# Two-layer modulated transformer: LRU mixer, latent attention, gated FFNs, final norm

A Trainium2 kernel in Tile, and a series of changes to it. Each change is traced through the code, then its result is given.

The kernel works on 768 token columns, 512 latent and 256 context, with most of its products split into high and low float32r halves and three matmuls per term. `Stream` loads raw weights into two `raw` slots, splits them into `wh` and `wl` tiles in a window of units, and moves the window on when `done` frees its oldest unit. The LRU mixer follows the token list `STEPS`; `ffn0` computes four hidden tiles plainly and the other eighteen by seven products each, four of them on operand sums that `differences` builds. Modulation products are spread between the other matmuls by `ada_step`, and `ada_until` finishes what is left. Dependencies between tile accesses are tracked from the written order, and a tile waits for a slot of its tag until the earlier holder's last access.

## The kernel

This version passes the check below. Parts that the changes do not touch are left out, as marked.

~~~python
import math
from contextlib import ExitStack
import concourse.bass as bass
import concourse.tile as tile
from concourse import mybir
from concourse.masks import make_identity
from concourse._compat import with_exitstack
F32 = mybir.dt.float32
F32R = mybir.dt.float32r
AF = mybir.ActivationFunctionType
ALU = mybir.AluOpType
AX = mybir.AxisListType
P = 128
D = 1024
KT = D // P
SEQ = 512
CTX = 256
T = SEQ + CTX
NT = T // P
HID = 2816
EPS = 1e-6
HEADS = 8
NOPE = 128
ROPE = 64
SM_SCALE = (NOPE + ROPE) ** -0.5
LAT = slice(0, SEQ)
CTXS = slice(SEQ, T)
PARTS = (LAT, CTXS)
NB_W = 4
NB_RAW = 2
NB_ADA = 2
ENTRY_AT = (12, 6)
START = (
# ... lines 34 to 36 left out
ATTENTION = (
# ... lines 38 to 52 left out
class Stream:
# ... lines 54 to 61 left out
    def load(self, cols, emit):
        self.loads.append([cols, emit, 0])
        return len(self.loads) - 1
    def unit(self, load, n, pieces):
        return self.mixed([(load, dst, src, None, None) for dst, src in pieces])
# ... lines 67 to 71 left out
    def fill(self):
        while self.loaded < min(len(self.loads), self.hold, min(self.raw, default=self.loaded) + NB_RAW):
            cols, emit, _ = self.loads[self.loaded]
            t = self.raw_pool.tile([P, 2048], F32, name=f"raw{self.loaded}", tag="raw")
# ... lines 76 to 78 left out
    def advance(self, limit=1 << 30):
        nc = self.nc
        self.flush()
        while self.split < min(len(self.units), self.base + NB_W + sum(i >= self.base for i in self.more), limit):
            i = self.split
            pool = self.more.get(i, self.w_pool)
            hi = pool.tile([P, 1024], F32R, name=f"wh{i}", tag="wh")
            lo = pool.tile([P, 1024], F32R, name=f"wl{i}", tag="wl")
# ... lines 87 to 95 left out
    def _low(self, i, q):
# ... lines 97 to 102 left out
        if self.loads[load][2] == 0:
            del self.raw[load]
            self.fill()
    def flush(self):
        while self.pending:
            self._low(*self.pending.pop(0))
    def get(self, i):
        if any(j == i for j, _ in self.pending):
            self.flush()
        return self.tiles[i]
    def done(self, i):
        self.freed.add(i)
        while self.base in self.freed:
            self.freed.discard(self.base)
            del self.tiles[self.base]
            self.base += 1
        self.advance()
@with_exitstack
def kernel_body(ctx, tc, x, c, ctx_in, c_ctx, ada_w, ada_b, norm_mix_g, norm_ffn_g, ffn_w_in,
# ... lines 122 to 126 left out
    const = ctx.enter_context(tc.tile_pool(name="const", bufs=1))
    raw_pool = ctx.enter_context(tc.tile_pool(name="raw", bufs=NB_RAW))
    w_pool = ctx.enter_context(tc.tile_pool(name="w", bufs=NB_W))
    big = ctx.enter_context(tc.tile_pool(name="big", bufs=1))
    tmp = ctx.enter_context(tc.tile_pool(name="tmp", bufs=2))
    hstack, adastack = ExitStack(), ExitStack()
    skip = ctx.enter_context(tc.tile_pool(name="skip", bufs=1, side="right")).tile([P, 248], F32, name="skip")
    nc.gpsimd.memset(skip, 0.0)
    hpool = hstack.enter_context(tc.tile_pool(name="h0", bufs=1, side="right"))
    hh = hpool.tile([P, KT, T], F32R, name="hh0")
    hl = hpool.tile([P, KT, T], F32R, name="hl0")
    ada_pool = adastack.enter_context(tc.tile_pool(name="ada", bufs=NB_ADA, side="right"))
    psa = ctx.enter_context(tc.tile_pool(name="psa", bufs=1, space=bass.MemoryType.PSUM))
    psx = ctx.enter_context(tc.tile_pool(name="psx", bufs=1, space=bass.MemoryType.PSUM))
    psstack = []
    def ps_layout(shape=None):
        if psstack:
            psstack.pop()[0].close()
        n, cols = shape
        es = ExitStack()
        psstack.append((es, es.enter_context(tc.tile_pool(name=f"ps{cols}", bufs=n, space=bass.MemoryType.PSUM))))
    ctx.callback(lambda: psstack.pop()[0].close())
    ps_layout((3, 1024))
    def ps_main(name):
        return psstack[0][1].tile([P, 1024], F32, name=name, tag="main")
    def ps_bank(name):
        return psstack[0][1].tile([P, 512], F32, name=name, tag="bank")
    def ps_aux(name):
        return psx.tile([P, 512], F32, name=name, tag="aux")
    ident = const.tile([P, P], F32, name="ident")
    make_identity(nc, ident)
    ones = const.tile([P, P], F32, name="ones")
# ... lines 159 to 161 left out
    xpool = xload.enter_context(tc.tile_pool(name="xload", bufs=1))
    rows_c = xpool.tile([16, P], F32, name="rows_c")
    rows_b = xpool.tile([P, P], F32, name="rows_b")
    rows_d = xpool.tile([101, P], F32, name="rows_d")
    nc.sync.dma_start(rows_c[0:8, :], c.rearrange("o (k p) -> (o k) p", p=P))
    nc.scalar.dma_start(rows_c[8:16, :], c_ctx.rearrange("(k p) -> k p", p=P))
    xtok = xpool.tile([P, NT, D], F32, name="xtok")
# ... lines 169 to 173 left out
    QK = 2
    ada0_tiles = {}
    def ada0_load(q):
        for kq in range(KT // QK):
            t = xpool.tile([P, QK, 2, 256], F32, name=f"ada0_{q}_{kq}", tag="ada0", bufs=8)
# ... lines 179 to 186 left out
    N_ADA = [4 * KT, 14 * KT, 16 * KT]
    ada_tiles = {}
    ada_state = {"loaded": 0, "used": 0, "evac": None, "sums": None, "bufs": NB_ADA}
    def ada_fill(eng=nc.gpsimd):
        while ada_state["loaded"] < min(N_ADA[0], ada_state["used"] + ada_state["bufs"]):
            i = ada_state["loaded"]
            l, ch, k, *half = adas[i]
            if half:
                c0 = ch * D + half[0] * 512
                t = ada_state["pool"].tile([P, 512], F32, name=f"ada{i}", tag="ada", bufs=3)
                eng.dma_start(t, ada_w[l, k * P:(k + 1) * P, c0:c0 + 512])
            else:
                t = ada_pool.tile([P, 1024], F32, name=f"ada{i}", tag="ada")
                eng.dma_start(t, ada_w[l, k * P:(k + 1) * P, ch * D:(ch + 1) * D])
            ada_tiles[i] = t
            ada_state["loaded"] += 1
    nc.gpsimd.dma_start(rows_b[0:96, :], ada_b.rearrange("l (r p) -> (l r) p", p=P))
    nc.gpsimd.dma_start(rows_b[96:112, :], norm_mix_g.rearrange("l (r p) -> (l r) p", p=P))
    nc.gpsimd.dma_start(rows_b[112:128, :], norm_ffn_g.rearrange("l (r p) -> (l r) p", p=P))
    for lo_, hi_, src in (
        (0, 8, final_norm_g.rearrange("(r p) -> r p", p=P)),
# ... lines 208 to 213 left out
    ):
        nc.gpsimd.dma_start(rows_d[lo_:hi_, :], src)
    st = Stream(nc, raw_pool, w_pool)
    def flat(t):
        return t[:, :]
    def std_units(w, col0, ncols, row0=0, kt=KT, ucols=P):
        ln = st.load(kt * ncols, lambda t: nc.sync.dma_start(
            t[:, :kt * ncols].rearrange("p (k n) -> p k n", k=kt),
            w[row0:row0 + kt * P, col0:col0 + ncols].rearrange("(k p) n -> p k n", p=P)))
        ids = []
        for u in range(ncols // ucols):
            dst = lambda t: t[:, :kt * ucols].rearrange("p (k n) -> p k n", k=kt)
            src = lambda t, u=u: t[:, :kt * ncols].rearrange("p (k n) -> p k n", k=kt)[
                :, :, u * ucols:(u + 1) * ucols]
            ids.append(st.unit(ln, kt * ucols, [(dst, src)]))
        return ids
    u_units, gate_units = [None] * 4, [[None] * 2 for _ in range(4)]
    g_units, lo_units = [[None] * 2 for _ in range(4)], [[None] * 2 for _ in range(4)]
    def lru_out_unit(n, half):
        return std_units(lru_w_out[0], half * 512, 512, row0=n * 256, kt=2, ucols=512)[0]
    def lru_gate_unit(n, d):
        def emit(t):
            for g in range(2):
                nc.sync.dma_start(t[:, g * 512:(g + 1) * 512].rearrange("p (k n) -> p k n", k=2),
                                  lru_gate_w[0, d, g, n].rearrange("(k p) n -> p k n", p=P))
        return st.unit(st.load(1024, emit), 1024, [(flat, lambda t: t[:, :1024])])
    STEPS = (
        "g01 a t000 w G01 T000 t001 w e000 T001 a g10 e001 G10 a q000 s000 q001 a t011 t010 w s001 a T010 "
        "e010 T011 e011 u10 q010 w a a s010 q011 c10 u11 w c11 s011 a a w g11 t100 w T100 m0 G11 w a a "
        "t101 e100 T101 e101 q101 g20 q100 G20 w a o00 t110 T110 t111 T111 w a a s101 s100 o01 o02 e111 "
        "o03 o04 o05 o06 q111 e110 w s111 o07 w a u20 c20 a a q110 s110 w w u21 c21 g21 m1 a a t200 G21 "
        "T200 w e200 t201 o10 a o11 T201 o12 o13 e201 w q200 a q201 s201 w s200 a t210 T210 a t211 T211 "
        "e211 w u30 e210 c30 q210 w o14 o15 q211 s210 a a s211 w u31 c31 o16 a w o17 a t301 t300 m2 T300 "
        "e300 T301 e301 a t310 w T310 t311 a e310 T311 o20 o21 a e311 q300 q310 o22 q311 w o23 g30 q301 s300 a "
        "w s310 G30 w o24 s301 o25 g31 s311 G31 o26 w m3 o27 w").split()
    g_units[0][0], = std_units(lru_w_in[0], 0, P)
    u_units[0] = [std_units(lru_w_in[0], D + i * P, P)[0] for i in range(2)]
    for op, *f in STEPS:
        n, *f = map(int, f or "0")
        if op == "u" and f[0] == 0:
            u_units[n] = std_units(lru_w_in[0], D + n * 256, 256)
        elif op == "g":
            g_units[n][f[0]], = std_units(lru_w_in[0], n * 256 + f[0] * P, P)
        elif op == "o" and f[0] % 4 == 0:
            lo_units[n][f[0] // 4] = lru_out_unit(n, f[0] // 4)
        elif op == "t" and gate_units[n][f[0]] is None:
            gate_units[n][f[0]] = lru_gate_unit(n, f[0])
    lo_units[3] = [lru_out_unit(3, i) for i in range(2)]
    HPH = (8, 8, 6)
    ffn_units = [[], []]
    def add_ffn(l):
        h0 = 0
        for nh in HPH:
# ... lines 267 to 272 left out
            for m in range(0, KT, 2):
                outs += std_units(ffn_w_out[l], m * P, 256, row0=h0 * P, kt=nh)
            ffn_units[l].append((ins, outs))
            h0 += nh
    PAIRS0 = (4, 2, 4, 4, 4, 4)
    PLAIN0 = 4
    H2 = T // 2
    ORDER = (1, 5, 6, 2, 7, 3, 4)
# ... lines 281 to 288 left out
    def strassen_units(js):
# ... lines 290 to 299 left out
        def sum4(j):
            a12 = block(st.raw[loads[j]], 1)
            dve.tensor_tensor(a12, a12, temps[j][6], op=ALU.subtract)
        raw_block = {1: 0, 2: 1, 3: 1, 7: 2, 4: 3}
        seq = [(j, p) for j in js for p in ORDER]
        for u in range(0, len(seq), 2):
            pieces = []
            for h, (j, p) in enumerate(seq[u:u + 2]):
# ... lines 308 to 310 left out
                else:
                    src = lambda t, j=j, p=p: temps[j][p]
                pieces.append((loads[j], dst, src, (lambda j=j: sums(j)) if p == 1 else None,
                               (lambda j=j: sum4(j)) if p == 2 else None))
            i = st.mixed(pieces)
            for h, (j, p) in enumerate(seq[u:u + 2]):
                s0_units[j, p] = (i, h, h == len(pieces) - 1)
    def add_ffn0():
        h0 = 0
        for nh in PAIRS0:
            js = list(range(h0, h0 + nh))
            if h0 == 0:
                for j in range(0, PLAIN0, 2):
                    n = min(2, PLAIN0 - j)
                    gu = std_units(ffn_w_in[0], j * P, n * P)
                    uu = std_units(ffn_w_in[0], HID + j * P, n * P)
                    s0_plain.extend(zip(gu, uu))
            if js[max(0, PLAIN0 - h0):]:
                strassen_units(js[max(0, PLAIN0 - h0):])
            uc = 1024 // nh
            outs = []
            for m in range(0, D, 2048 // nh):
                outs += std_units(ffn_w_out[0], m, 2048 // nh, row0=h0 * P, kt=nh, ucols=uc)
            s0_out.append((h0, nh, outs))
            h0 += nh
    add_ffn0()
# ... lines 337 to 372 left out
    cols_b = const.tile([P, P], F32, name="cols_b")
    cols_d = const.tile([P, 101], F32, name="cols_d")
    csil = const.tile([P, KT, 32], F32, name="csil")
    dve.memset(csil, 0.0)
    pick = const.tile([P, 2, 32], F32, name="pick")
# ... lines 378 to 380 left out
    srow = xpool.tile([16, P], F32, name="srow")
    ss6 = const.tile([P, NT], F32, name="ss6")
# ... lines 383 to 389 left out
    mod = const.tile([P, 2, 6, 2, KT], F32, name="mod")
    gm = const.tile([P, 4, 2, KT], F32, name="gm")
# ... lines 392 to 397 left out
    def ada0_step(q, kq):
        if kq == 0:
            ada_ps["q"] = psa.tile([P, 512], F32, name=f"psada0{q}", tag="ada")
# ... lines 401 to 409 left out
    def ada0_evac(q):
        k0, w = PARTS0[q]
        n, r = 64 * w, slice(k0, k0 + w)
        sb = xpool.tile([P, 256], F32, name=f"ada0sb{q}", tag="adasb", bufs=1)
# ... lines 414 to 422 left out
    def ada_evac(wait=False):
        if ada_state["evac"] is None:
            return
        i, l, ch, sb = ada_state["evac"]
        if wait and ada_state["calls"] < 2:
            ada_state["calls"] += 1
            return
# ... lines 430 to 452 left out
    def ada_add():
# ... lines 454 to 457 left out
        if half == 0:
            ada_ps["half"] = psa.tile([P, 512], F32, name=f"psada{i}", tag="ada")
# ... lines 460 to 465 left out
    def ada_copy(i, l, ch, ps):
        sb = ada_state["sb"](i)
        act.activation(sb, ps[:, :256], AF.Copy)
        ada_state["evac"], ada_state["calls"] = (i, l, ch, sb), 0
    def ada_product(i, t, l, ch, k, half=None):
        n = 256 if half is None else 128
        if k == 0 and not half:
            ada_ps[0] = psa.tile([P, 512], F32, name=f"psada{i}", tag="ada")
# ... lines 474 to 479 left out
    def ada_one():
# ... lines 481 to 485 left out
        ada_fill()
    def ada_step(n=1):
        if ada_state["sums"]:
            ada_state["calls"] += 1
            if ada_state["calls"] < 2:
                return
            ada_add()
        else:
            ada_evac(True)
        for _ in range(n):
            if ada_state["used"] < N_ADA[0] and not ada_state["sums"]:
                ada_one()
    def ada_until(l, ch):
        n = sum(1 for a in adas if a[:2] <= (l, ch)) - ada_state["used"]
        for _ in range(n):
            ada_add()
            ada_evac()
            ada_one()
        if n >= 0:
            ada_add()
            ada_evac()
    xT = big.tile([P, KT, T], F32, name="xT")
# ... lines 508 to 520 left out
    def to_cols(rows, n, cols):
        pt = ps_aux(f"pt_{n}")
        pe.transpose(pt[:, :n], rows, ident[:n, :n])
        dve.tensor_copy(cols, pt[:, :n])
    CTXG, LATG = (1, CTXS), (0, LAT)
    HALF0, HALF1 = (0, slice(0, 256)), (0, slice(256, SEQ))
    rst = const.tile([P, NT], F32, name="rst")
    acc = big.tile([P, T], F32, name="acc")
    def tiles_of(s):
        return range(s.start // P, s.stop // P)
    def rstd(ss, dst, n):
        dve.tensor_scalar(dst, ss, 1.0 / n, EPS, op0=ALU.mult, op1=ALU.add)
        act.activation(dst, dst, AF.Sqrt)
        dve.reciprocal(dst, dst)
# ... lines 535 to 542 left out
    def diagonals(s, name):
        dg = tmp.tile([P, T], F32, name=f"dg_{name}", tag="nt")
# ... lines 545 to 547 left out
    def bcast(s, dg, R):
        for i in range(len(tiles_of(s))):
            pe.matmul(R[:, i * P:(i + 1) * P], ones, dg[:, i * P:(i + 1) * P], start=True, stop=True)
    def norm_tile(k, w, l, ch, R, roff, group, hh, hl):
        v, s = group
        n = s.stop - s.start
        t = tmp.tile([P, T], F32, name=f"nt{w}_{k}_{s.start}", tag="nt")
# ... lines 555 to 561 left out
        def __init__(self, w, l, ch, group, hh, hl, name):
            self.a = (w, l, ch)
            self.group, self.h, self.name, self.low = group, (hh, hl), name, None
# ... lines 565 to 568 left out
        def spread(self):
            self.R = ps_aux(f"R_{self.name}")
            bcast(self.group[1], self.dg, self.R)
# ... lines 572 to 598 left out
    def entry(units, na, nb, nk=2, at=ENTRY_AT):
        hh, hl = na.h
        def mm(j, k, g):
            u, ps, off, _ = units[j]
            wh, wl = st.get(u)
            mm3(ps, wk(wh, k), wk(wl, k), hh[:, k], hl[:, k], [g[1]], k == 0, k == KT - 1, off)
        js = [j for j in range(len(units)) if units[j][3]]
        first = [(j, k) for k in range(KT) for j in js[:nk]] + [(j, k) for j in js[nk:] for k in range(KT)]
        for i, (j, k) in enumerate(first):
            mm(j, k, na.group)
            if i == len(first) - 1 - at[0]:
                st.flush()
                nb.stats()
            if i == len(first) - 1 - at[1]:
                nb.spread()
        low = None
        for k in range(KT):
            low, last = norm_tile(k, *nb.a, nb.R, 0, nb.group, hh, hl), low
            if last:
                last()
                if k - 1 < KT - 2:
                    for j in range(len(units)):
                        mm(j, k - 1, nb.group)
        low()
        for j in range(len(units)):
            for k in (KT - 2, KT - 1):
                mm(j, k, nb.group)
    accs = []
    sq_from, last_sq = [None], [None]
    def final_gain(m, s):
        dve.tensor_scalar(xT[:, m, s], xT[:, m, s], fin_g[:, m:m + 1], None, op0=ALU.mult)
    def flush_acc():
        while accs:
            accs.pop(0)()
    def residual(m, ps, l, ch, group, stat):
# ... lines 634 to 637 left out
        if stat:
# ... lines 639 to 643 left out
            else:
# ... lines 645 to 651 left out
                if not at_end:
                    accs.append(lambda: nc.gpsimd.tensor_tensor(acc[:, s], acc[:, s], sq, op=ALU.add))
    def mm3(ps, wh, wl, xh, xl, parts, first, last, off=0):
        for i, (a, b) in enumerate(((wh, xh), (wh, xl), (wl, xh))):
            for s in parts:
                pe.matmul(ps[:, off + s.start:off + s.stop], a, b[:, s],
                          start=first and i == 0, stop=last and i == 2)
    def wk(t, k, n=P):
        return t[:, k * n:(k + 1) * n]
    def prod(ps, unit, xh, xl, parts, kt=KT, off=0, at=None):
        wh, wl = st.get(unit)
        for k in range(kt):
            if at and k in at:
                at[k]()
            mm3(ps, wk(wh, k), wk(wl, k), xh[:, k], xl[:, k], parts, k == 0, k == kt - 1, off)
    SL = [LAT, CTXS]
    Rs = acc
    sp = const.tile([P, 16], F32, name="sp")
    lam = cols_d[:, 80:96]
    t1 = const.tile([P, 16], F32, name="t1")
    t2 = const.tile([P, 16], F32, name="t2")
    t3 = const.tile([P, 16], F32, name="t3")
    m4 = const.tile([P, 16], F32, name="m4")
    p4 = const.tile([P, 16], F32, name="p4")
    m8 = const.tile([P, 16], F32, name="m8")
    gbh = const.tile([P, 32], F32, name="gbh")
# ... lines 678 to 703 left out
    def op_X():
        rstd(ss6, rst, D)
        p0.append(ps_main("R0"))
        for t in range(NT):
            dg = xpool.tile([P, P], F32, name=f"dgx{t}")
            dve.tensor_scalar(dg, ident, rst[:, t:t + 1], None, op0=ALU.mult)
            pe.matmul(p0[0][:, t * P:(t + 1) * P], ones, dg, start=True, stop=True)
    def op_Y():
        act.activation(Rs, p0.pop()[:, :T], AF.Copy)
        p0.extend(ps_main(f"p0_{i}") for i in range(3))
    def op_n(k):
        lows[k] = [norm_tile(k, 0, 0, 0, Rs, g[1].start, g, hh, hl) for g in (LATG, CTXG)]
    def op_l(k):
        for low in lows[k]:
            low()
    def op_p(k, u):
        wh, wl = st.get(first3[u])
        mm3(p0[u], wk(wh, k), wk(wl, k), hh[:, k], hl[:, k], SL, k == 0, k == KT - 1)
    def op_A():
        ada_fill(nc.sync)
        st.hold = len(st.loads)
        st.fill()
# ... lines 726 to 733 left out
    lp = lru.enter_context(tc.tile_pool(name="lru", bufs=1))
    ada_state["sb"] = lambda i: lp.tile([P, 256], F32, name=f"adasb{i}", tag="adasb", bufs=1)
    lt = lambda nm, tag, bufs, dt=F32, sh=T: lp.tile([P, sh] if isinstance(sh, int) else sh, dt,
# ... lines 737 to 746 left out
    def conv_split(y, uh, ul, kk):
        act.activation(uh[:, kk, :], y, AF.Copy)
        dve.tensor_tensor(ul[:, kk, :], y, uh[:, kk, :].bitcast(F32), op=ALU.subtract)
    def lru_out(n, m, mt, group, stat=False):
# ... lines 751 to 760 left out
    def gate(n, d, kk, g, uh, ul):
# ... lines 762 to 766 left out
        tag, bufs = ("gel", 4) if (n, d, g) == (3, 1, 1) else (f"tg{g}", 4 - 2 * g)
        th = lt(f"tg{n}{d}{kk}{g}", tag, bufs)
        gi = (d * 2 + g) * 8 + 2 * n + kk
        act.activation(th, ps[:, :T], AF.Tanh, scale=0.5, bias=gbh[:, gi:gi + 1])
        gs["t", n, d, kk, g] = th
        if kk == g == 1:
            used.append(gate_units[n][d])
    def decay(n, d, kk, y):
        tr, ti = gs["t", n, d, kk, 0], gs["t", n, d, kk, 1]
# ... lines 776 to 780 left out
        else:
            a = tmp.tile([P, T], F32, name=f"a{n}{d}{kk}", tag="nt")
# ... lines 783 to 800 left out
    def gelu_of(n, kk, ps):
        ge = lt(f"gel{n}_{kk}", "gel", 4)
        act.activation(ge, ps[:, :T], AF.Gelu_apprx_tanh)
        gel[n, kk] = ge
        used.append(g_units[n][kk])
    def out_tile_of(n, m, mt):
        ada_until(0, 2)
        lru_out(n, m, mt, None)
        if m % 4 == 3:
            used.append(lo_units[n][m // 4])
    def gated_states(n):
        tag = "m" if n < 3 else "u"
        mts[n] = [lt(f"m{i}{n}", f"{tag}{i}", 1, F32R, [P, 2, T]) for i in "hl"]
        for kk in range(2):
            y = gel[n, kk]
            dve.tensor_tensor(y, gs["t", n, 0, kk, 0], y, op=ALU.mult)
            act.activation(mts[n][0][:, kk, :], y, AF.Copy)
        for kk in range(2):
            dve.tensor_tensor(mts[n][1][:, kk, :], gel[n, kk], mts[n][0][:, kk, :].bitcast(F32),
# ... lines 820 to 822 left out
    def new_block(n):
        uc[n] = [lt(f"u{i}{n}", f"u{i}", 1, F32R, [P, 2, T]) for i in "hl"]
    pss = {}
    def product(op, n, kk):
        pss[op, n, kk] = ps = ps_main(f"{op}{n}_{kk}")
        prod(ps, (u_units if op == "u" else g_units)[n][kk], hh, hl, SL)
    def convolution(n, kk):
# ... lines 830 to 832 left out
        conv_split(ycs[n, kk], *uc[n], kk)
        used.append(u_units[n][kk])
    new_block(0)
    st.low_engine, age = dve, 0
    gelu_of(0, 0, p0[0])
    st.done(used.pop())
    ada_step()
    for kk in range(2):
        ycs[0, kk] = conv(kk, p0[1 + kk])
    for kk in range(2):
        conv_split(ycs[0, kk], *uc[0], kk)
        st.done(u_units[0][kk])
        st.flush()
    for op, *f in STEPS:
        n, *f = map(int, f or "0")
# ... lines 848 to 855 left out
        elif op == "w":
            if used:
                st.done(used.pop(0))
        elif op == "e":
            decay(n, *f, ycs[n, f[1]])
# ... lines 861 to 868 left out
            out_tile_of(n, *f, mts[n])
        else:
            ada_step()
        age = age + 1 if st.pending and op != "w" else 0
        if age == 4:
            st.flush()
    st.low_engine = nc.gpsimd
    for i in used:
        st.done(i)
    ada_until(0, 5)
    for m in range(KT):
        lru_out(3, m, mts[3], CTXG, True)
        if m == 0:
            st.flush()
    na = Norm(2, 0, 3, CTXG, hh, hl, "f0a")
    nb = Norm(2, 0, 3, LATG, hh, hl, "f0b")
    def last_lru(m):
        lru_out(3, m, mts[3], LATG, True)
        if m % 4 == 3:
            st.done(lo_units[3][m // 4])
    st.low_engine = dve
    boundary([lambda m=m: last_lru(m) for m in range(KT)], na, at=(1,2,1))
    lru.close()
    def ffn(l, na, nb, nxt):
# ... lines 893 to 895 left out
        with ExitStack() as es:
            fp = es.enter_context(tc.tile_pool(name=f"ffn{l}", bufs=1))
            sq_from[0] = lambda name: fp.tile([P, T], F32, name=name, tag="sg", bufs=2)
            ada_state["pool"] = fp
            def pair_ps(nm):
                t = ps_main(nm)
                return t, t, SEQ
            for ph, (ins, outs) in enumerate(ffn_units[l]):
                nh = len(ins)
                ah = fp.tile([P, 8, T], F32R, name=f"ah{l}{ph}", tag="ah")
                al = fp.tile([P, 8, T], F32R, name=f"al{l}{ph}", tag="al")
                made = {}
                if ph == 0:
                    u = []
                    for j, i in ((0, 0), (1, 0), (0, 1)):
                        if i == 0:
                            made[j] = [ps_main(f"f{l}{j}g"), None, 0]
                        else:
                            made[j][1:] = made[j][0], SEQ
                        u.append((ins[j][i], made[j][i], i and made[j][2], True))
                    entry(u, na, nb, 2, (10, 5))
                    st.low_engine = dve
                    N_ADA.pop(0)
                for j, (gu, uu) in enumerate(ins):
                    pg, pu, off = made.get(j, (None, None, 0))
                    if pg is None:
                        pg, pu, off = pair_ps(f"f{l}{ph}{j}")
                        prod(pg, gu, hh, hl, sl)
                        ada_step(2)
                        prod(pu, uu, hh, hl, sl, off=off)
                    elif pu is None:
                        pu, off = pg, SEQ
                        prod(pu, uu, hh, hl, sl, off=off)
                    sg = fp.tile([P, T], F32, name=f"sg{l}{ph}{j}", tag="sg", bufs=2)
                    act.activation(sg[:, :n], pg[:, :n], AF.Silu)
                    dve.tensor_tensor(sg[:, :n], sg[:, :n], pu[:, off:off + n], op=ALU.mult)
                    act.activation(ah[:, j, :n], sg[:, :n], AF.Copy)
                    dve.tensor_tensor(al[:, j, :n], sg[:, :n], ah[:, j, :n].bitcast(F32), op=ALU.subtract)
                    st.done(gu)
                    st.done(uu)
                    ada_step(2)
                if ph == 0:
                    ada_until(1, 5)
                lastp = ph == len(ffn_units[l]) - 1
# ... lines 940 to 948 left out
                if lastp:
                    for m in range(4, KT):
                        out_tile(m, (ga,), False)
                        st.flush()
                    st.low_engine = nc.gpsimd
                    boundary([lambda m=m: out_tile(m, (gb,), True) for m in range(4, KT)], nxt)
    def ffn0(na, nb, nxt):
        ga, gb = na.group, nb.group
        with ExitStack() as es:
            fp = es.enter_context(tc.tile_pool(name="ffn0", bufs=1))
            ah = fp.tile([P, 4, T], F32R, name="ah0")
            al = fp.tile([P, 4, T], F32R, name="al0")
            th = [fp.tile([P, 4, H2], F32R, name=f"t{i}h") for i in range(3)] + [hh[:, 0:4, H2:]]
            tl = [fp.tile([P, 4, H2], F32R, name=f"t{i}l") for i in range(3)] + [hl[:, 0:4, H2:]]
            late = [t[:, 2:4, :].rearrange("p a (b n) -> p (a b) n", n=H2) for t in (ah, al)]
            stemp = lambda name: fp.tile([P, 512], F32, name=name, tag="s", bufs=2)
            ptemp = lambda name: fp.tile([P, H2], F32, name=name, tag="p5", bufs=2)
            sums_pool.append(stemp)
            sq_from[0] = stemp
            ada_state["pool"] = adastack.enter_context(tc.tile_pool(name="ada1", bufs=3, side="right"))
            ada_state["sb"] = lambda i: acc[:, 512:T]
            ada_state["bufs"] = 3
            N_ADA.pop(0)
            A, B = slice(0, H2), slice(H2, T)
            ops7 = {1: (0, hh, hl, A), 2: (4, hh, hl, A), 3: (4, hh, hl, B), 4: (0, th[3], tl[3], slice(0, H2))}
            ops7.update({p: (0, th[i], tl[i], slice(0, H2)) for p, i in ((5, 0), (6, 1), (7, 2))})
            def product(p, j, ps, first, last):
                unit, h, _ = s0_units[j, p]
                wh, wl = st.get(unit)
                k0, xh, xl, s = ops7[p]
                for k in range(4):
                    o = h * 512 + k * P
                    for q, (w, x) in enumerate(((wh, xh), (wh, xl), (wl, xh))):
                        pe.matmul(ps, w[:, o:o + P], x[:, k0 + k, s], start=first and k == 0 and q == 0,
                                  stop=last and k == 3 and q == 2, skip_group_check=not first)
            def release(p, j):
                unit, _, last = s0_units[j, p]
                if last:
                    st.done(unit)
            def differences(kp):
                if kp:
                    x = [[stemp(f"x{kp}{i}")[:, :H2] for i in range(2)], [ptemp(f"x{kp}{i}") for i in (2, 3)]]
                else:
                    x = [tmp.tile([P, T], F32, name=f"x{kp}{i}", tag="nt") for i in range(2)]
                    x = [[t[:, A], t[:, B]] for t in x]
                for i in range(2):
                    for y, s in zip(x[i], (A, B)):
                        k = kp + 4 * i
                        dve.tensor_tensor(y, hh[:, k, s].bitcast(F32), hl[:, k, s].bitcast(F32), op=ALU.add)
                (a0, b0), (a1, b1) = x
                dve.tensor_tensor(a0, b0, a0, op=ALU.subtract)
                dve.tensor_tensor(b0, b1, b0, op=ALU.subtract)
                dve.tensor_tensor(b1, b1, a0, op=ALU.subtract)
                dve.tensor_tensor(a1, a1, b1, op=ALU.subtract)
                f = (a0, b1, b0, a1)
                dh, dl = th[:3] + [late[0]], tl[:3] + [late[1]]
                for i in range(4):
                    act.activation(dh[i][:, kp, :], f[i], AF.Copy)
                for i in range(4):
                    dve.tensor_tensor(dl[i][:, kp, :], f[i], dh[i][:, kp, :].bitcast(F32), op=ALU.subtract)
            def split_hidden(i, g):
                act.activation(ah[:, i, :], g, AF.Copy)
                dve.tensor_tensor(al[:, i, :], g, ah[:, i, :].bitcast(F32), op=ALU.subtract)
            def out_tile(c, m, groups, ks, ps=None):
# ... lines 1013 to 1016 left out
                for k in ks:
                    o = k * (1024 // nh) + m % per * P
                    for q, (w, x) in enumerate(((wh, ah), (wh, al), (wl, ah))):
                        for v, s in groups:
                            pe.matmul(ps[v], w[:, o:o + P], x[:, k, s], start=k == 0 and q == 0,
                                      stop=k == nh - 1 and q == 2)
                return ps
            def out_done(c, m):
                per = 8 // s0_out[c][1]
                if m % per == per - 1:
                    st.done(s0_out[c][2][m // per])
            split = []
            on_pe = lambda: ada_state["used"] < 8 * KT
            def pair(j, i, last):
                g = tmp.tile([P, T], F32, name=f"g0{j}", tag="nt")
                p5 = ptemp(f"p5{j}")
                y, z, x = (ps_bank(f"{c}{j}")[:, :H2] for c in "yzx")
                product(1, j, x, True, True)
                act.activation(g[:, A], x, AF.Copy)
                while split:
                    split.pop()()
                release(1, j)
                ada_step()
                product(5, j, z, True, True)
                act.activation(p5, z, AF.Copy)
                release(5, j)
                product(6, j, x, False, True)
                act.activation(g[:, B], x, AF.Copy)
                release(6, j)
                product(2, j, y, True, True)
                dve.tensor_tensor(g[:, A], g[:, A], y, op=ALU.add)
                act.activation(g[:, A], g[:, A], AF.Silu)
                release(2, j)
                if on_pe():
                    ada_step()
                product(7, j, x, False, True)
                dve.tensor_tensor(p5, p5, x, op=ALU.add)
                release(7, j)
# ... lines 1055 to 1058 left out
                product(4, j, x, False, True)
                dve.tensor_tensor(g[:, B], g[:, B], p5, op=ALU.mult)
                dve.tensor_tensor(g[:, A], g[:, A], x, op=ALU.mult)
                if last:
                    split_hidden(i, g)
                else:
                    split.append(lambda: split_hidden(i, g))
                release(4, j)
            def plain(j, pg, pu):
                gu, uu = s0_plain[j]
                if pg is None:
                    pg = ps_main(f"f0{j}g")
                    prod(pg, gu, hh, hl, SL)
                if pu is None:
                    pu = ps_main(f"f0{j}u")
                    prod(pu, uu, hh, hl, SL)
                g = tmp.tile([P, T], F32, name=f"g0{j}", tag="nt")
                act.activation(g, pg[:, :T], AF.Silu)
                dve.tensor_tensor(g, g, pu[:, :T], op=ALU.mult)
                if j < 2:
                    split_hidden(j, g)
                else:
                    split.append(lambda: split_hidden(j, g))
                st.done(gu)
                st.done(uu)
            made = [ps_main(f"f0{j}g") for j in range(2)] + [ps_main("f00u")]
            entry([(s0_plain[0][0], made[0], 0, True), (s0_plain[1][0], made[1], 0, True),
                   (s0_plain[0][1], made[2], 0, True)], na, nb)
            st.low_engine = dve
            plain(0, made[0], made[2])
            differences(0)
            plain(1, made[1], None)
            ada_step()
            differences(1)
            plain(2, None, None)
            ada_step()
            differences(2)
            differences(3)
            plain(3, None, None)
            act.activation(th[3], late[0].bitcast(F32), AF.Copy)
            dve.tensor_copy(tl[3], late[1].bitcast(F32))
            ada_step()
            while split:
                split.pop(0)()
            ps_layout((6, 512))
            for c, (h0, nh, outs) in enumerate(s0_out):
                for j in range(max(h0, PLAIN0), h0 + nh):
                    pair(j, j - h0, j == h0 + nh - 1)
                lastp = c == len(s0_out) - 1
                if lastp:
                    ada_until(1, 4)
                    for m in range(KT):
                        ps = out_tile(c, m, (ga,), range(nh))
                        residual(m, lambda s: ps[1], 0, 5, ga, True)
                        if m == 0:
                            st.flush()
                    st.low_engine = nc.gpsimd
                    def last(m):
                        ps = out_tile(c, m, (gb,), range(nh))
                        residual(m, lambda s: ps[0], 0, 5, gb, True)
                        out_done(c, m)
                    boundary([lambda m=m: last(m) for m in range(KT)], nxt, at=(1, 2, 1))
                    return
                n0 = nh - 1 if c else 2
                three = [out_tile(c, m, (gb, ga), range(n0)) for m in range(3)]
                for m in range(KT):
# ... lines 1125 to 1130 left out
                    out_done(c, m)
                    ada_step(1 if nh < 4 or on_pe() else 2)
    na1 = Norm(1, 1, 0, CTXG, hh, hl, "m1a")
    nb1 = Norm(1, 1, 0, LATG, hh, hl, "m1b")
# ... lines 1135 to 1139 left out
    def mla_mix():
        es = ExitStack()
        mp = es.enter_context(tc.tile_pool(name="mla", bufs=1))
        cosb = mp.tile([P, SEQ], F32, name="cosb", tag="ropeh")
        sinb = mp.tile([P, SEQ], F32, name="sinb", tag="ropel")
        nc.scalar.dma_start(cosb, rope_cos)
        nc.scalar.dma_start(sinb, rope_sin)
        kvh = mp.tile([P, 2, T], F32R, name="kvh")
        kvl = mp.tile([P, 2, T], F32R, name="kvl")
        cqh = mp.tile([P, 3, SEQ], F32R, name="cqh")
        cql = mp.tile([P, 3, SEQ], F32R, name="cql")
        ka = mp.tile([P, T], F32R, name="ka")
        kb = mp.tile([P, T], F32R, name="kb")
        es1 = ExitStack()
        m1 = es1.enter_context(tc.tile_pool(name="mla1", bufs=1))
        ckv = m1.tile([P, 2, T], F32, name="ckv")
        akv = m1.tile([P, T], F32, name="akv")
        aq = acc[:, LAT]
        kro = m1.tile([P, T], F32, name="kro")
        ksh = m1.tile([P, SEQ], F32, name="ksh")
        pA, pB, pC = ps_main("ckv1"), ps_main("ckv0"), ps_main("kr")
        entry([(mla["ckv1"], pA, 0, True), (mla["ckv0"], pB, 0, True), (mla["kr"], pC, 0, True)], na1, nb1)
        st.low_engine = nc.gpsimd
        used = [mla["ckv1"], mla["ckv0"], mla["kr"]]
        op, hp, es2 = [], [], ExitStack()
        pss, dgs, nts, vt, kt_, qt, qr, prs, pth, ot = ({} for _ in range(10))
        cq = [psa.tile([P, 512], F32, name="cq0", tag="ada")]
        small = const.tile([P, 3, 8], F32, name="small")
        swap = [(i + 16) % 32 for i in range(32)]
        def squares(ps, n, accd, first):
            if first:
                act.activation(accd, ps[:, :n], AF.Square)
            else:
                sq = tmp.tile([P, T], F32, name=f"sqm{n}", tag="nt")
                act.activation(sq[:, :n], ps[:, :n], AF.Square)
                dve.tensor_tensor(accd, accd, sq[:, :n], op=ALU.add)
        def split_ps(dh, dl, ps):
            act.activation(dh, ps, AF.Copy)
            dve.tensor_tensor(dl, ps, dh.bitcast(F32), op=ALU.subtract)
        def rope(dst, src, sh, scale):
# ... lines 1180 to 1183 left out
        def lat_rstd(sq, s, n, name):
            col_rstd([sq], s, n, name)
            dgs[name] = diagonals(s, name)
        def norm_high(src, dh, k, n, g0, name, Rp):
            t = nts[name, k] = tmp.tile([P, T], F32, name=f"nl{name}{k}", tag="nt")
            dve.scalar_tensor_tensor(t[:, :n], src, cols_d[:, g0 + k:g0 + k + 1], Rp[:, :n],
                                     op0=ALU.mult, op1=ALU.mult)
            act.activation(dh[:, k, :], t[:, :n], AF.Copy)
        def norm_low(dh, dl, k, n, name):
            dve.tensor_tensor(dl[:, k, :], nts[name, k][:, :n], dh[:, k, :].bitcast(F32), op=ALU.subtract)
# ... lines 1194 to 1205 left out
        def op_y(i):
            squares(cq[i], SEQ, aq, i == 0)
        def op_D():
            lat_rstd(akv, slice(0, T), 256, "kv")
        def op_F():
            pss["F"] = ps_main("Rkv")
            bcast(slice(0, T), dgs["kv"], pss["F"])
        def op_N(k):
            norm_high(ckv[:, k, :], kvh, k, T, 99, "kv", pss["F"])
        def op_M(k):
            norm_low(kvh, kvl, k, T, "kv")
        def op_X():
            act.activation(kro[:, CTXS], pC[:, CTXS], AF.Copy)
            rope(kro[:, LAT], pC[:, LAT], ksh, 1.0)
        def op_Y():
            act.activation(ka, kro, AF.Copy)
            dve.tensor_tensor(kb, kro, ka.bitcast(F32), op=ALU.subtract)
        def op_H():
            hstack.close()
            es1.close()
            op.append(es.enter_context(tc.tile_pool(name="headout", bufs=1)))
            hp.append(es2.enter_context(tc.tile_pool(name="heads", bufs=1)))
        def op_d():
            lat_rstd(aq, LAT, 384, "cq")
# ... lines 1230 to 1233 left out
        def op_n(k):
            norm_high(cq[k], cqh, k, SEQ, 96, "cq", aq)
        def op_m(k):
            norm_low(cqh, cql, k, SEQ, "cq")
# ... lines 1238 to 1245 left out
        def op_K(h):
            kt_[h] = [hp[0].tile([P, T], F32R, name=f"k{c}{h}", tag=f"k{c}", bufs=2) for c in "hl"]
            split_ps(*kt_[h], pss["k", h][:, :T])
# ... lines 1249 to 1260 left out
        def op_V(p, g):
            n = 2 if g else 4
            vt[p, g] = [op[0].tile([P, n, 256], F32R, name=f"v{s}{p}{g}", tag=f"v{s}{g}", bufs=2 - g) for s in "hl"]
# ... lines 1264 to 1277 left out
        def op_Q(h):
            ps = pss["q", h]
            q = qt[h] = [hp[0].tile([P, SEQ], F32R, name=f"q{c}{h}", tag=f"q{c}", bufs=2) for c in "hl"]
# ... lines 1281 to 1289 left out
        def op_R(p):
            xs = nts["r", p] = tmp.tile([P, T], F32, name=f"qx{p}", tag="nt")[:, :SEQ]
            sh = tmp.tile([P, T], F32, name=f"qs{p}", tag="nt")[:, :SEQ]
            rope(xs, pss["r", p][:, :SEQ], sh, SM_SCALE)
        def op_P(h):
# ... lines 1295 to 1297 left out
            q = hp[0].tile([P, SEQ], F32R, name=f"qa{h}", tag="qa", bufs=3)
# ... lines 1299 to 1301 left out
        KC = ((0, 384, 0), (384, 768, 512))
# ... lines 1303 to 1310 left out
        def op_x(h, b):
# ... lines 1312 to 1314 left out
            pr = prs[h, b] = hp[0].tile([P, 2, 384], F32, name=f"p{h}{b}", tag="pr", bufs=2)
# ... lines 1316 to 1318 left out
        def op_z(h, b):
            i = (4 * h + b) % 8
            act.activation(prs[h, b], prs[h, b], AF.Copy, scale=small[:, 1, i:i + 1])
# ... lines 1322 to 1325 left out
        def probs(h, b):
            return (pss["t", h, b][:, :T].rearrange("p (t n) -> p t n", n=P),
                    [x[:, :, b % 2 * P:(b % 2 + 1) * P] for x in pth[h, b // 2]])
        def op_T(h, b):
            if b % 2 == 0:
                pth[h, b // 2] = [hp[0].tile([P, NT, 256], F32R, name=f"pt{c}{h}{b}", tag=f"pt{c}", bufs=1) for c in "hl"]
            pv, (ph, pl) = probs(h, b)
            act.activation(ph, pv, AF.Copy)
        def op_U(h, b):
            pv, (ph, pl) = probs(h, b)
            dve.tensor_tensor(pl, pv, ph.bitcast(F32), op=ALU.subtract)
# ... lines 1337 to 1346 left out
        def op_o(h, half):
            if half == 0 and h < 5:
                ot[h] = [op[0].tile([P, SEQ], F32R, name=f"o{c}{h}", tag=f"o{c}", bufs=5) for c in "hl"]
            elif half == 0 and h == 5:
                ot[h] = [mp.tile([P, SEQ], F32R, name=f"o{c}{h}", tag=f"rope{c}") for c in "hl"]
            elif half == 0 and h == 6:
                t = [op[0].tile([P, 4, 256], F32R, name=f"o{c}{h}", tag=f"v{c}0", bufs=2) for c in "hl"]
# ... lines 1354 to 1366 left out
        def wo_tile(m, group):
            residual(m, wo_product(1, m, (group,)), 1, 2, group, True)
        def op_W(m):
            pss["W", m] = wo_product(0, m, (LATG,))
            uses(mla["wo"][0][m // 2], 2)
        def op_S(m):
            residual(m, pss["W", m], 1, 2, LATG, False)
        def op_w():
            if used:
                st.done(used.pop(0))
# ... lines 1377 to 1386 left out
        sqp = es.enter_context(tc.tile_pool(name="sq", bufs=2))
        sq_from[0] = lambda name: sqp.tile([P, SEQ], F32, name=name, tag="sq")
        more = ctx.enter_context(tc.tile_pool(name="more", bufs=1, side="right"))
# ... lines 1390 to 1397 left out
        hpool = ctx.enter_context(tc.tile_pool(name="h1", bufs=1, side="right"))
        na2.h = nb2.h = (hpool.tile([P, KT, SEQ], F32R, name="hh1"), hpool.tile([P, KT, SEQ], F32R, name="hl1"))
# ... lines 1400 to 1404 left out
    class Final:
        def __init__(self, group, name):
            self.s, self.name = group[1], name
        def stats(self):
            flush_acc()
            col_rstd([acc], self.s, D, self.name)
        def transposes(self, ps, t, k0, k1, src=None):
            for k in range(k0, k1):
                pe.transpose(ps[:, k * P:(k + 1) * P], (xT[:, k] if src is None else src)[:, t * P:(t + 1) * P], ident)
        def spread(self):
            for t in tiles_of(self.s):
                ps = ps_main(f"fin{t}")
                self.transposes(ps, t, 0, KT)
                o = raw_pool.tile([P, 2048], F32, name=f"fo{t}", tag="raw")[:, :D]
                act.activation(o, ps, AF.Copy, scale=rst[:, t:t + 1])
                nc.sync.dma_start(out[0, t * P:(t + 1) * P, :], o)
        def tiles(self, k0, k1):
            pass
        def last(self):
            r = tiles_of(self.s)
            sq = last_sq[0]
            xg = tmp.tile([P, T], F32, name="xg", tag="nt")
# ... lines 1427 to 1433 left out
            os = [raw_pool.tile([P, 2048], F32, name=f"fo{t}", tag="raw") for t in r]
# ... lines 1435 to 1442 left out
_INS = ["x", "c", "ctx", "c_ctx", "ada_w", "ada_b", "norm_mix_g", "norm_ffn_g", "ffn_w_in", "ffn_w_out",
        "lru_w_in", "lru_conv_w", "lru_conv_b", "lru_gate_w", "lru_gate_b", "lru_lambda", "lru_w_out",
        "mla_w_in", "mla_q_norm_g", "mla_kv_norm_g", "mla_w_uq", "mla_w_ukv", "mla_w_o", "final_norm_g"]
_OUTS = [((1, 512, 1024), "float32")]
# ... lines 1447 to 1456 left out
def kernel(**inputs):
# ... lines 1458 to 1466 left out
    for name, a in given.items():
        arrays[f"in_{name}_dram"] = a
        args.append(nc.dram_tensor(f"in_{name}_dram", a.shape, _mybir.dt.from_np(a.dtype), kind="ExternalInput").ap())
    for i, (shape, dtype) in enumerate(_OUTS):
        dt = _mybir.dt.from_np(_np.dtype(dtype))
        args.append(nc.dram_tensor(f"out_{i}_dram", shape, dt, kind="ExternalOutput").ap())
# ... lines 1473 to 1477 left out
~~~

## The check

Each version is built for the chip and then run in the instruction-level simulator with its race detector on. The run must end, and the outputs must be finite and agree with the reference within bounds. A version can fail by a data race (a PSUM bank conflict among them), a semaphore race, a deadlock, NaN or inf, wrong values, a read of memory that it has not written, or a refusal by the build. The simulator fills memory that was never written with NaN and refuses most reads of bytes that still belong to an earlier tile. Tile gives a tile its slot at its first write; tiles of one tag take their slots in the order in which the code first writes them, while other ready work may be reordered; a deadlock over slots is found when the kernel is built.

## Change 1, to the kernel above

~~~diff
--- before.py
+++ after.py
@@ -921,7 +921,6 @@
                     if pg is None:
                         pg, pu, off = pair_ps(f"f{l}{ph}{j}")
                         prod(pg, gu, hh, hl, sl)
-                        ada_step(2)
                         prod(pu, uu, hh, hl, sl, off=off)
                     elif pu is None:
                         pu, off = pg, SEQ
@@ -933,7 +932,9 @@
                     dve.tensor_tensor(al[:, j, :n], sg[:, :n], ah[:, j, :n].bitcast(F32), op=ALU.subtract)
                     st.done(gu)
                     st.done(uu)
-                    ada_step(2)
+                    ada_step()
+                    ada_step()
+                    ada_step()
                 if ph == 0:
                     ada_until(1, 5)
                 lastp = ph == len(ffn_units[l]) - 1
@@ -986,7 +987,7 @@
                 if last:
                     st.done(unit)
             def differences(kp):
-                if kp:
+                if kp == 1:
                     x = [[stemp(f"x{kp}{i}")[:, :H2] for i in range(2)], [ptemp(f"x{kp}{i}") for i in (2, 3)]]
                 else:
                     x = [tmp.tile([P, T], F32, name=f"x{kp}{i}", tag="nt") for i in range(2)]
~~~

The change replaces the two `ada_step(2)` calls per hidden tile in `ffn` with three single `ada_step()` calls after the release of its units, and makes `differences` use `stemp` and `ptemp` only for `kp == 1`. Two things are to be checked: whether each `nt` slot taken by `differences` can be freed by work issued earlier, and whether `ada_until(1, 5)` still completes every pending modulation chunk.

`plain(2, None, None)` takes an `nt` tile for `g` and, since `j < 2` is false, only queues `split_hidden(2, g)`. Tag `nt` of `tmp` has `bufs=2`. `differences(2)` comes next; with `kp == 1` false it asks for two more `nt` tiles. `x[0]` takes the second slot, and `x[1]` needs the slot that `g` holds.

`g` is freed only when `split_hidden(2, g)` has read it. That call writes `ah[:, 2, :]`, which is part of `late[0]`, so it must follow `act.activation(th[3], late[0].bitcast(F32), AF.Copy)`. The copy reads all four rows of `late[0]`, and row 2 is written by `differences(2)` from `a1`, which lies in `x[1]`. `x[0]` cannot go either, because some of its readers combine it with `x[1]`. Three tiles want two slots, and the circle closes.

`ada_until(1, 5)` counts its turns from what `ada_state["used"]` has left, so a different number of earlier steps only changes how many turns it takes. The `nt` tag alone stops the build.

Verdict: it deadlocks.

Result: the version deadlocked.

~~~text
DeadlockException: Deadlock detected!
Tile x21_3621 (needed by I-3624, InstTensorTensor from kernel.py::998) is waiting for a slot of tag 'nt' of pool 'tmp' (bufs=2); all of that tag's slots are held by g02_3604, x20_3620.
Tile raw35_3764 (needed by I-3765, InstDMACopy from kernel.py::286) is waiting for a slot of tag 'raw' of pool 'raw' (bufs=2); all of that tag's slots are held by raw33_3467, raw34_3608.
Tile ada38_3847 (needed by I-3848, InstDMACopy from kernel.py::197) is waiting for a slot of tag 'ada' of pool 'ada1' (bufs=3); all of that tag's slots are held by ada35_3484, ada36_3618, ada37_3777.
If the tiles on a line above must be live at the same time, raise bufs= for their tag or give some of them another tag.
  line 1474, in kernel: with _tile.TileContext(nc) as tc:
~~~

## Change 2, to the kernel above

~~~diff
--- before.py
+++ after.py
@@ -833,7 +833,6 @@
         conv_split(ycs[n, kk], *uc[n], kk)
         used.append(u_units[n][kk])
     new_block(0)
-    st.low_engine, age = dve, 0
     gelu_of(0, 0, p0[0])
     st.done(used.pop())
     ada_step()
@@ -869,10 +868,6 @@
             out_tile_of(n, *f, mts[n])
         else:
             ada_step()
-        age = age + 1 if st.pending and op != "w" else 0
-        if age == 4:
-            st.flush()
-    st.low_engine = nc.gpsimd
     for i in used:
         st.done(i)
     ada_until(0, 5)
~~~

The change removes the switch of `st.low_engine` to `dve` during the LRU steps, its return to `nc.gpsimd`, and the flush of `st.pending` at age four. Two things are to be checked: whether every pending low half is written before a matmul reads its `wl` tile, and whether each `raw` slot is still released in time for the loads that `fill` issues.

`prod` fetches its weights with `wh, wl = st.get(unit)`. `get` calls `self.flush()` when a pending pair has `j == i`, and `flush` sends every pair through `_low`. `done` ends in `self.advance()`, whose first act is also `self.flush()`. A low half left pending is therefore issued ahead of the matmuls that fetch its unit, or at the next `w` step that calls `done`. Both engines can run it: `raw_pool` and `w_pool` are SBUF pools, and the Trainium skill's SBUF page lets every engine read SBUF and all but TensorE write it.

`_low` deletes `self.raw[load]` at count zero and calls `self.fill()` on the spot. `fill` stops at `min(self.raw, default=self.loaded) + NB_RAW`. With loads k and k+1 live the limit is k+2, so load k+2 is issued only after the last read of load k. A later flush delays the load with its reader and never puts it in front.

The age test called no `advance`, and `advance` empties `pending` before it splits, so its loop starts from the same raw tiles. After `STEPS`, `for i in used` drains the rest.

Verdict: it passes the check.

Result: the version passed the check.

## Change 3, on top of change 2

~~~diff
--- before.py
+++ after.py
@@ -1031,7 +1031,6 @@
                 while split:
                     split.pop()()
                 release(1, j)
-                ada_step()
                 product(5, j, z, True, True)
                 act.activation(p5, z, AF.Copy)
                 release(5, j)
@@ -1042,8 +1041,7 @@
                 dve.tensor_tensor(g[:, A], g[:, A], y, op=ALU.add)
                 act.activation(g[:, A], g[:, A], AF.Silu)
                 release(2, j)
-                if on_pe():
-                    ada_step()
+                ada_step()
                 product(7, j, x, False, True)
                 dve.tensor_tensor(p5, p5, x, op=ALU.add)
                 release(7, j)
~~~

The change drops the `ada_step()` after `release(1, j)` in `pair` and makes the one after `release(2, j)` unconditional. Two things are to be checked: whether `ada_until(1, 4)` completes every modulation chunk left over before its values are read, and whether each result held in `acc[:, 512:T]` is consumed before `ada_copy` or `residual` writes those columns again.

`pair` in the version it starts from stepped once after `release(1, j)` and again while `used` was below `8 * KT` = 64; now it steps once. `used` can only lag. In the last group `ada_until(1, 4)` stands before the first `residual` and before `boundary`. It sets `n` to the entries up to `(1, 4)` less `ada_state["used"]`, runs `ada_add()`, `ada_evac()` and `ada_one()` `n` times, then `ada_add()` and `ada_evac()` once more. A lag enlarges `n`, and the remainder is done before the layer 1 norms.

`ada_copy` fills `acc[:, 512:T]`, 256 columns, and sets `calls` to 0. `ada_evac(True)` returns early twice and goes on at the third step. A step in `ffn0` issues at most two products, so at most six follow the copy, while the next chunk has `KT` = 8 row blocks.

Inside `ada_until` an `ada_evac()` without wait precedes every `ada_one()`. Its closing `ada_evac()` precedes `residual`, whose queued add goes into `acc[:, s]`. Each result is taken before its columns are written again.

Verdict: it passes the check.

Result: the version passed the check.

## Change 4, on top of change 2

~~~diff
--- before.py
+++ after.py
@@ -1054,10 +1054,7 @@
                 product(4, j, x, False, True)
                 dve.tensor_tensor(g[:, B], g[:, B], p5, op=ALU.mult)
                 dve.tensor_tensor(g[:, A], g[:, A], x, op=ALU.mult)
-                if last:
-                    split_hidden(i, g)
-                else:
-                    split.append(lambda: split_hidden(i, g))
+                split.append(lambda: split_hidden(i, g))
                 release(4, j)
             def plain(j, pg, pu):
                 gu, uu = s0_plain[j]
@@ -1067,6 +1064,9 @@
                 if pu is None:
                     pu = ps_main(f"f0{j}u")
                     prod(pu, uu, hh, hl, SL)
+                if j == PLAIN0 - 1:
+                    act.activation(th[3], late[0].bitcast(F32), AF.Copy)
+                    dve.tensor_copy(tl[3], late[1].bitcast(F32))
                 g = tmp.tile([P, T], F32, name=f"g0{j}", tag="nt")
                 act.activation(g, pg[:, :T], AF.Silu)
                 dve.tensor_tensor(g, g, pu[:, :T], op=ALU.mult)
~~~

The change makes `pair` always queue `split_hidden` on `split`, and repeats the copies of `late` into `th[3]` and `tl[3]` inside the last `plain` call. Two things are to be checked: whether `ah` and `al` hold every hidden tile of a group before `out_tile` reads it, and whether those copies follow the last product reading `hh` and `hl` and precede any overwrite of `late`.

`split` is drained inside `pair`, by `while split:` after `product(1, j, x, True, True)`. The last pair of a group used to call `split_hidden(i, g)` at once; now it only appends, and the next drain lies in the first pair of the next group. Between the two stands `out_tile`, which multiplies `x[:, k, s]` of `ah` and `al` for every `k` up to `nh - 1`.

In group 1 (`h0` = 4, `nh` = 2) the last pair is tile 5, with `i` = 1. When `out_tile` reads `ah[:, 1]` it still holds tile 1 from `plain(1)`, while the weights are the rows of tile 5. Tiles 9, 13, 17 and 21 are missed in the same way, and the queued split of tile 21 never runs. The stale tiles are finite, so the sums are wrong without NaN.

The copies into `th[3]` and `tl[3]` are sound. They follow the products of `plain(3)`, the last readers of `hh[:, 0:4, H2:]`, and `differences(3)` has filled `late`. The same copies still stand after `plain(3, None, None)`, before the queued splits overwrite `late`.

Verdict: it gives wrong values.

Result: the version gave wrong values.

~~~text
output 0 (1, 512, 1024): relative error 8.603e-01 (under 2e-2 is asked for); farthest at (0, 344, 98): -8.44256591796875 for -0.5287448167800903
~~~

## Change 5, on top of change 2

~~~diff
--- before.py
+++ after.py
@@ -1070,31 +1070,22 @@
                 g = tmp.tile([P, T], F32, name=f"g0{j}", tag="nt")
                 act.activation(g, pg[:, :T], AF.Silu)
                 dve.tensor_tensor(g, g, pu[:, :T], op=ALU.mult)
-                if j < 2:
-                    split_hidden(j, g)
-                else:
-                    split.append(lambda: split_hidden(j, g))
+                split_hidden(j, g)
                 st.done(gu)
                 st.done(uu)
+                ada_step()
             made = [ps_main(f"f0{j}g") for j in range(2)] + [ps_main("f00u")]
             entry([(s0_plain[0][0], made[0], 0, True), (s0_plain[1][0], made[1], 0, True),
                    (s0_plain[0][1], made[2], 0, True)], na, nb)
             st.low_engine = dve
             plain(0, made[0], made[2])
             differences(0)
+            differences(1)
             plain(1, made[1], None)
-            ada_step()
-            differences(1)
-            plain(2, None, None)
-            ada_step()
             differences(2)
             differences(3)
-            plain(3, None, None)
-            act.activation(th[3], late[0].bitcast(F32), AF.Copy)
-            dve.tensor_copy(tl[3], late[1].bitcast(F32))
-            ada_step()
-            while split:
-                split.pop(0)()
+            for j in range(2, PLAIN0):
+                plain(j, None, None)
             ps_layout((6, 512))
             for c, (h0, nh, outs) in enumerate(s0_out):
                 for j in range(max(h0, PLAIN0), h0 + nh):
~~~

The change makes `plain` run `split_hidden` and `ada_step` at once, groups the `differences` calls before `plain(2)`, and removes the copies of `late` and the draining of `split`. Two things are to be checked: whether `differences` finds free `nt`, `s` and `p5` slots in the new order, and whether `th[3]` and `tl[3]` hold the fourth operand when `product(4, ...)` reads them.

`plain(0)` reads its `nt` tile in `split_hidden` at once, so `differences(0)` finds both `nt` slots with their readers issued. `differences(1)` takes two `s` and two `p5` tiles, and both tags have `bufs=2`. `differences(2)` and `differences(3)` ask for them again after the earlier readers have been issued. `plain(2)` and `plain(3)` take one `nt` tile each. These slots come free in order.

`th[3]` is `hh[:, 0:4, H2:]` and `tl[3]` is `hl[:, 0:4, H2:]`. The fourth operand, `a1`, is written by `differences` into `late[0]` and `late[1]`, because `dh` is `th[:3] + [late[0]]`. Only `act.activation(th[3], late[0].bitcast(F32), AF.Copy)` and `dve.tensor_copy(tl[3], late[1].bitcast(F32))` carried it over, and both are removed.

`plain(2)` and `plain(3)` then write `ah[:, 2, :]` and `ah[:, 3, :]`, which are `late` itself. `ops7[4]` still names `th[3]` and `tl[3]`, so `product(4, j, x, False, True)` multiplies the original normalised columns. Its sum enters `g[:, A]` in all eighteen pairs: finite but wrong values.

Verdict: it gives wrong values.

Result: the version gave wrong values.

~~~text
output 0 (1, 512, 1024): relative error 9.044e-01 (under 2e-2 is asked for); farthest at (0, 253, 98): 3.0864174365997314 for -6.798507213592529
~~~

## Change 6, on top of change 2

~~~diff
--- before.py
+++ after.py
@@ -239,13 +239,13 @@
         return st.unit(st.load(1024, emit), 1024, [(flat, lambda t: t[:, :1024])])
     STEPS = (
         "g01 a t000 w G01 T000 t001 w e000 T001 a g10 e001 G10 a q000 s000 q001 a t011 t010 w s001 a T010 "
-        "e010 T011 e011 u10 q010 w a a s010 q011 c10 u11 w c11 s011 a a w g11 t100 w T100 m0 G11 w a a "
+        "e010 T011 e011 u10 q010 w a a s010 q011 c10 u11 w s011 a a w g11 c11 t100 w T100 m0 G11 w a a "
         "t101 e100 T101 e101 q101 g20 q100 G20 w a o00 t110 T110 t111 T111 w a a s101 s100 o01 o02 e111 "
         "o03 o04 o05 o06 q111 e110 w s111 o07 w a u20 c20 a a q110 s110 w w u21 c21 g21 m1 a a t200 G21 "
-        "T200 w e200 t201 o10 a o11 T201 o12 o13 e201 w q200 a q201 s201 w s200 a t210 T210 a t211 T211 "
+        "T200 o10 w e200 t201 a o11 T201 o12 o13 e201 w q200 a q201 s201 w s200 a t210 T210 a t211 T211 "
         "e211 w u30 e210 c30 q210 w o14 o15 q211 s210 a a s211 w u31 c31 o16 a w o17 a t301 t300 m2 T300 "
-        "e300 T301 e301 a t310 w T310 t311 a e310 T311 o20 o21 a e311 q300 q310 o22 q311 w o23 g30 q301 s300 a "
-        "w s310 G30 w o24 s301 o25 g31 s311 G31 o26 w m3 o27 w").split()
+        "e300 T301 e301 a t310 w T310 t311 a e310 a T311 e311 q300 q310 q311 g30 q301 s300 s310 s301 w w "
+        "a g31 s311 w o20 o21 G30 o22 G31 w m3 w o23 o24 o25 o26 o27").split()
     g_units[0][0], = std_units(lru_w_in[0], 0, P)
     u_units[0] = [std_units(lru_w_in[0], D + i * P, P)[0] for i in range(2)]
     for op, *f in STEPS:
@@ -916,7 +916,6 @@
                     if pg is None:
                         pg, pu, off = pair_ps(f"f{l}{ph}{j}")
                         prod(pg, gu, hh, hl, sl)
-                        ada_step(2)
                         prod(pu, uu, hh, hl, sl, off=off)
                     elif pu is None:
                         pu, off = pg, SEQ
@@ -928,7 +927,9 @@
                     dve.tensor_tensor(al[:, j, :n], sg[:, :n], ah[:, j, :n].bitcast(F32), op=ALU.subtract)
                     st.done(gu)
                     st.done(uu)
-                    ada_step(2)
+                    ada_step()
+                    ada_step()
+                    ada_step()
                 if ph == 0:
                     ada_until(1, 5)
                 lastp = ph == len(ffn_units[l]) - 1
@@ -981,7 +982,7 @@
                 if last:
                     st.done(unit)
             def differences(kp):
-                if kp:
+                if kp == 1:
                     x = [[stemp(f"x{kp}{i}")[:, :H2] for i in range(2)], [ptemp(f"x{kp}{i}") for i in (2, 3)]]
                 else:
                     x = [tmp.tile([P, T], F32, name=f"x{kp}{i}", tag="nt") for i in range(2)]
~~~

The change reorders entries in `STEPS`, replaces `ada_step(2)` pairs in `ffn` with three single calls, and limits `stemp` and `ptemp` in `differences` to `kp == 1`. Two things are to be checked: whether the new `STEPS` order lets every `main`, `gel` and weight slot be freed before its next writer, and whether each `nt` slot `differences` takes is freed by work issued earlier.

In `STEPS`, `g30` and `g31` now both stand ahead of `G30`, which takes two of the three tiles of `ps_layout((3, 1024))`. Tag `gel` has four slots, for two tiles per block and the two that `gate` takes at `(3, 1, 1)`; `m2` still stands before `T310`, `G30` and `G31`. This list is not where the build stops.

`plain(2, None, None)` in `ffn0` takes one of the two `nt` slots for `g` and queues `split_hidden(2, g)`. `differences(2)` now fails the test `kp == 1` and asks for two `nt` tiles. `x[0]` gets the remaining slot, and `x[1]` waits for `g`.

`split_hidden(2, g)` writes `ah[:, 2, :]`, a part of `late[0]`, so it must follow the copy of `late[0]` into `th[3]`. That copy reads row 2 of `late[0]`, which `differences(2)` writes from `a1`, a half of `x[1]`. So `x[1]` waits for `g`, `g` for the copy, and the copy for `x[1]`; `x[0]` is also kept by readers that need `x[1]`. No slot of the tag can come free.

Verdict: it deadlocks.

Result: the version deadlocked.

~~~text
DeadlockException: Deadlock detected!
Tile x21_3621 (needed by I-3624, InstTensorTensor from kernel.py::993) is waiting for a slot of tag 'nt' of pool 'tmp' (bufs=2); all of that tag's slots are held by g02_3604, x20_3620.
Tile raw35_3764 (needed by I-3765, InstDMACopy from kernel.py::286) is waiting for a slot of tag 'raw' of pool 'raw' (bufs=2); all of that tag's slots are held by raw33_3467, raw34_3608.
Tile ada38_3847 (needed by I-3848, InstDMACopy from kernel.py::197) is waiting for a slot of tag 'ada' of pool 'ada1' (bufs=3); all of that tag's slots are held by ada35_3484, ada36_3618, ada37_3777.
If the tiles on a line above must be live at the same time, raise bufs= for their tag or give some of them another tag.
  line 1469, in kernel: with _tile.TileContext(nc) as tc:
~~~

## Change 7, on top of change 2

This one passes the check and is taken as given; later changes start from it.

~~~diff
--- before.py
+++ after.py
@@ -239,13 +239,13 @@
         return st.unit(st.load(1024, emit), 1024, [(flat, lambda t: t[:, :1024])])
     STEPS = (
         "g01 a t000 w G01 T000 t001 w e000 T001 a g10 e001 G10 a q000 s000 q001 a t011 t010 w s001 a T010 "
-        "e010 T011 e011 u10 q010 w a a s010 q011 c10 u11 w c11 s011 a a w g11 t100 w T100 m0 G11 w a a "
+        "e010 T011 e011 u10 q010 w a a s010 q011 c10 u11 w s011 a a w g11 c11 t100 w T100 m0 G11 w a a "
         "t101 e100 T101 e101 q101 g20 q100 G20 w a o00 t110 T110 t111 T111 w a a s101 s100 o01 o02 e111 "
         "o03 o04 o05 o06 q111 e110 w s111 o07 w a u20 c20 a a q110 s110 w w u21 c21 g21 m1 a a t200 G21 "
-        "T200 w e200 t201 o10 a o11 T201 o12 o13 e201 w q200 a q201 s201 w s200 a t210 T210 a t211 T211 "
+        "T200 o10 w e200 t201 a o11 T201 o12 o13 e201 w q200 a q201 s201 w s200 a t210 T210 a t211 T211 "
         "e211 w u30 e210 c30 q210 w o14 o15 q211 s210 a a s211 w u31 c31 o16 a w o17 a t301 t300 m2 T300 "
-        "e300 T301 e301 a t310 w T310 t311 a e310 T311 o20 o21 a e311 q300 q310 o22 q311 w o23 g30 q301 s300 a "
-        "w s310 G30 w o24 s301 o25 g31 s311 G31 o26 w m3 o27 w").split()
+        "e300 T301 e301 a t310 w T310 t311 a e310 a T311 e311 q300 q310 q311 g30 q301 s300 s310 s301 w w "
+        "a g31 s311 w o20 o21 G30 o22 G31 w m3 w o23 o24 o25 o26 o27").split()
     g_units[0][0], = std_units(lru_w_in[0], 0, P)
     u_units[0] = [std_units(lru_w_in[0], D + i * P, P)[0] for i in range(2)]
     for op, *f in STEPS:
@@ -916,7 +916,6 @@
                     if pg is None:
                         pg, pu, off = pair_ps(f"f{l}{ph}{j}")
                         prod(pg, gu, hh, hl, sl)
-                        ada_step(2)
                         prod(pu, uu, hh, hl, sl, off=off)
                     elif pu is None:
                         pu, off = pg, SEQ
@@ -928,7 +927,9 @@
                     dve.tensor_tensor(al[:, j, :n], sg[:, :n], ah[:, j, :n].bitcast(F32), op=ALU.subtract)
                     st.done(gu)
                     st.done(uu)
-                    ada_step(2)
+                    ada_step()
+                    ada_step()
+                    ada_step()
                 if ph == 0:
                     ada_until(1, 5)
                 lastp = ph == len(ffn_units[l]) - 1
~~~

## Change 8, on top of change 7

~~~diff
--- before.py
+++ after.py
@@ -916,6 +916,7 @@
                     if pg is None:
                         pg, pu, off = pair_ps(f"f{l}{ph}{j}")
                         prod(pg, gu, hh, hl, sl)
+                        ada_step(2)
                         prod(pu, uu, hh, hl, sl, off=off)
                     elif pu is None:
                         pu, off = pg, SEQ
@@ -927,9 +928,7 @@
                     dve.tensor_tensor(al[:, j, :n], sg[:, :n], ah[:, j, :n].bitcast(F32), op=ALU.subtract)
                     st.done(gu)
                     st.done(uu)
-                    ada_step()
-                    ada_step()
-                    ada_step()
+                    ada_step(2)
                 if ph == 0:
                     ada_until(1, 5)
                 lastp = ph == len(ffn_units[l]) - 1
~~~

The change replaces the three single `ada_step()` calls per hidden tile in `ffn` with one `ada_step(2)` between the gate and up products and another after the units are released. Two things are to be checked: whether each result in `acc[:, 512:T]` is consumed before `ada_copy` writes it again, and whether the `ada` tiles are loaded and freed in the order `ada_one` uses them.

`ada_copy` writes `acc[:, 512:T]` and sets `calls` to 0. `ada_evac(True)` returns early while `calls` is below 2, so the result is taken up at the third step after the copy. With `ada_step(2)` at most two products follow the copy in its own call and two in each of the next two: six in all. Another chunk would need `KT` = 8 row blocks of `ada_w` before its copy, and after `ada_until(1, 4)` only chunk `(1, 5)` is left for `ffn`. `ada_until(1, 5)` runs `ada_evac()` before every `ada_one()`. The columns are consumed first on either path.

`ada_fill` loads tile i only while `loaded` is below `used` + `bufs`, and `bufs` is 3, as is the tag in `fp`. Tile i+3 is thus requested after tile i has been counted as used. `ada_one` ends in `ada_fill()`, so two products in one call still alternate with two fills, in index order.

The step between `prod(pg, ...)` and `prod(pu, ...)` disturbs neither chain. `pg` and `pu` lie 512 columns apart, in different banks, and the matmuls of `ada_add` write in `psa`. The Trainium skill's PSUM page states that a first matmul clears bits only in its own bank.

Verdict: it passes the check.

Result: the version passed the check.

## Change 9, on top of change 7

~~~diff
--- before.py
+++ after.py
@@ -916,6 +916,7 @@
                     if pg is None:
                         pg, pu, off = pair_ps(f"f{l}{ph}{j}")
                         prod(pg, gu, hh, hl, sl)
+                        ada_step(2)
                         prod(pu, uu, hh, hl, sl, off=off)
                     elif pu is None:
                         pu, off = pg, SEQ
@@ -927,9 +928,7 @@
                     dve.tensor_tensor(al[:, j, :n], sg[:, :n], ah[:, j, :n].bitcast(F32), op=ALU.subtract)
                     st.done(gu)
                     st.done(uu)
-                    ada_step()
-                    ada_step()
-                    ada_step()
+                    ada_step(2)
                 if ph == 0:
                     ada_until(1, 5)
                 lastp = ph == len(ffn_units[l]) - 1
@@ -1032,7 +1031,6 @@
                 while split:
                     split.pop()()
                 release(1, j)
-                ada_step()
                 product(5, j, z, True, True)
                 act.activation(p5, z, AF.Copy)
                 release(5, j)
@@ -1043,8 +1041,7 @@
                 dve.tensor_tensor(g[:, A], g[:, A], y, op=ALU.add)
                 act.activation(g[:, A], g[:, A], AF.Silu)
                 release(2, j)
-                if on_pe():
-                    ada_step()
+                ada_step()
                 product(7, j, x, False, True)
                 dve.tensor_tensor(p5, p5, x, op=ALU.add)
                 release(7, j)
~~~

The change restores the two `ada_step(2)` calls in `ffn`, drops the `ada_step()` after `release(1, j)` in `pair`, and makes the one after `release(2, j)` unconditional. Two things are to be checked: whether `ada_until(1, 4)` completes every modulation chunk left over before its values are read, and whether each result in `acc[:, 512:T]` is consumed before `ada_copy` writes it again.

`ada_until(1, 4)` computes `n` when it is called, as the entries up to `(1, 4)` less `ada_state["used"]`. `pair` now makes one step where the version it starts from made one, or two while `used` was below 64, so `used` may arrive lower and never higher because of it. Each missing entry gets one turn of `ada_add()`, `ada_evac()`, `ada_one()`, and a last `ada_add()` and `ada_evac()` close the chunk. All of this precedes the `boundary` that leads to the next norm. The steps restored in `ffn` lie behind that point.

`act.activation(sb, ps[:, :256], AF.Copy)` writes the 256 columns of `acc[:, 512:T]`, and `calls` restarts at 0. Two steps return early from `ada_evac(True)` and the third goes on. With `ada_step(2)` at most two products follow the copy in its own call and four in the next two calls, six against the `KT` = 8 row blocks of the next chunk.

The closing `ada_evac()` also comes before `residual` queues its add into `acc[:, s]`. Every result is consumed before the next write.

Verdict: it passes the check.

Result: the version passed the check.
